# Cross-attention output stage: operand loads, raw weight buffers and weight preparation ahead of the output projection

A Trainium2 kernel in Tile, reviewed for correctness before it was run.

## The reference

~~~python
import jax, jax.numpy as jnp
from jax import lax
import numpy as np
D_MODEL = 1024
BATCH = 1
SEQ = 1024
DEPTH = 1
N_MEM = 256
D_MIX = D_MODEL
ML_HEADS = 4
ML_DH = D_MIX // 2 // ML_HEADS
ML_W = ML_HEADS * ML_DH
ML_CHUNK = 64
CONV_W = 4
FX_HEADS = 8
FX_DH = (D_MIX - ML_W) // FX_HEADS
FX_W = FX_HEADS * FX_DH
Q_BLOCK = 128
X_HEADS = 4
X_DH = D_MODEL // X_HEADS
D_FF = 4 * D_MODEL
EPS = 1e-6
IN_SIZES = (2 * ML_W, ML_W, ML_W, ML_HEADS, ML_HEADS, FX_W, FX_W, FX_W, FX_HEADS)
IN_COLS = 4 * ML_W + 2 * ML_HEADS + 3 * FX_W + FX_HEADS
kernel_name = "hymba_mlstm_fox_hybrid"
def rmsnorm(x, g):
    xf = x.astype(jnp.float32)
    y = xf * lax.rsqrt(jnp.mean(xf * xf, axis=-1, keepdims=True) + EPS)
    return (y * g.astype(jnp.float32)).astype(x.dtype)
def causal_conv(u, w, b):
    S = u.shape[1]
    up = jnp.pad(u, ((0, 0), (CONV_W - 1, 0), (0, 0)))
    out = b
    for j in range(CONV_W):
        out = out + up[:, j:j + S] * w[j]
    return out
def mlstm_chunkwise(q, k, v, ig, lf):
    B, S, H, dh = q.shape
    nc = S // ML_CHUNK
    k = k * (dh ** -0.5)
    def to_chunks(t):
        t = t.reshape((B, nc, ML_CHUNK) + t.shape[2:])
        return jnp.moveaxis(t, (1, 3), (0, 2))
    causal = jnp.tril(jnp.ones((ML_CHUNK, ML_CHUNK), dtype=bool))
    def body(carry, xs):
        C, n, m = carry
        qc, kc, vc, ic, fc = xs
        b = jnp.cumsum(fc, axis=-1)
        g = b[..., -1]
        dmat = b[..., :, None] - b[..., None, :] + ic[..., None, :]
        dmat = jnp.where(causal, dmat, -jnp.inf)
        m_inter = b + m[..., None]
        m_t = jnp.maximum(m_inter, jnp.max(dmat, axis=-1))
        scores = jnp.einsum('bhtd,bhsd->bhts', qc, kc) * jnp.exp(dmat - m_t[..., None])
        inter = jnp.exp(m_inter - m_t)
        num = (jnp.einsum('bhts,bhsd->bhtd', scores, vc)
               + inter[..., None] * jnp.einsum('bhed,bhtd->bhte', C, qc))
        den = scores.sum(-1) + inter * jnp.einsum('bhd,bhtd->bht', n, qc)
        h = num / jnp.maximum(jnp.abs(den), jnp.exp(-m_t))[..., None]
        a = g[..., None] - b + ic
        m_new = jnp.maximum(g + m, jnp.max(a, axis=-1))
        decay = jnp.exp(g + m - m_new)
        wa = jnp.exp(a - m_new[..., None])
        C_new = decay[..., None, None] * C + jnp.einsum('bhs,bhse,bhsd->bhed', wa, vc, kc)
        n_new = decay[..., None] * n + jnp.einsum('bhs,bhsd->bhd', wa, kc)
        return (C_new, n_new, m_new), h
    init = (jnp.zeros((B, H, dh, dh), jnp.float32), jnp.zeros((B, H, dh), jnp.float32),
            jnp.zeros((B, H), jnp.float32))
    _, hs = lax.scan(body, init, (to_chunks(q), to_chunks(k), to_chunks(v), to_chunks(ig), to_chunks(lf)))
    hs = jnp.moveaxis(hs, (0, 2), (1, 3))
    return hs.reshape(B, S, H, dh)
def forgetting_attention(q, k, v, lf):
    B, S, H, dh = q.shape
    nb = S // Q_BLOCK
    cT = jnp.cumsum(lf, axis=1).transpose(0, 2, 1)
    qb = q.reshape(B, nb, Q_BLOCK, H, dh).transpose(1, 0, 2, 3, 4)
    cb = cT.reshape(B, H, nb, Q_BLOCK).transpose(2, 0, 1, 3)
    kpos = jnp.arange(S)
    scale = dh ** -0.5
    def block(args):
        qi, ci, blk = args
        qpos = blk * Q_BLOCK + jnp.arange(Q_BLOCK)
        s = jnp.einsum('bqhd,bkhd->bhqk', qi, k, preferred_element_type=jnp.float32) * scale
        s = s + (ci[..., :, None] - cT[..., None, :])
        s = jnp.where(qpos[:, None] >= kpos[None, :], s, -jnp.inf)
        p = jax.nn.softmax(s, axis=-1)
        return jnp.einsum('bhqk,bkhd->bqhd', p.astype(v.dtype), v)
    out = lax.map(block, (qb, cb, jnp.arange(nb)))
    return out.transpose(1, 0, 2, 3, 4).reshape(B, S, H, dh)
def cross_attention(h, memn, w_q, w_kv, w_o):
    B, S, D = h.shape
    M = memn.shape[1]
    q = (h @ w_q).reshape(B, S, X_HEADS, X_DH)
    k, v = jnp.split(memn @ w_kv, 2, axis=-1)
    k = k.reshape(B, M, X_HEADS, X_DH)
    v = v.reshape(B, M, X_HEADS, X_DH)
    s = jnp.einsum('bqhd,bmhd->bhqm', q, k, preferred_element_type=jnp.float32) * (X_DH ** -0.5)
    p = jax.nn.softmax(s, axis=-1)
    o = jnp.einsum('bhqm,bmhd->bqhd', p.astype(v.dtype), v).reshape(B, S, D)
    return o @ w_o
def setup_inputs(seed: int = 0) -> dict:
    key = jax.random.key(seed)
    ks = jax.random.split(key, 24)
    f32 = jnp.float32
    def w(k, shape, fan_in):
        return jax.random.normal(k, shape, f32) * (fan_in ** -0.5)
    def gain(k, shape):
        return 1.0 + 0.1 * jax.random.normal(k, shape, f32)
    def small(k, shape):
        return 0.01 * jax.random.normal(k, shape, f32)
    return {
        "x": jax.random.normal(ks[0], (BATCH, SEQ, D_MODEL), f32),
        "mem": jax.random.normal(ks[1], (BATCH, N_MEM, D_MODEL), f32),
        "ln1": gain(ks[2], (DEPTH, D_MODEL)),
        "w_in": w(ks[3], (DEPTH, D_MODEL, IN_COLS), D_MODEL),
        "ml_conv_w": w(ks[4], (DEPTH, CONV_W, 2 * ML_W), CONV_W),
        "ml_conv_b": small(ks[5], (DEPTH, 2 * ML_W)),
        "ml_b_i": small(ks[6], (DEPTH, ML_HEADS)),
        "ml_b_f": 3.0 + 0.1 * jax.random.normal(ks[7], (DEPTH, ML_HEADS), f32),
        "ml_norm": gain(ks[8], (DEPTH, ML_W)),
        "fx_b_f": 3.0 + 0.1 * jax.random.normal(ks[9], (DEPTH, FX_HEADS), f32),
        "w_out": w(ks[10], (DEPTH, D_MIX, D_MODEL), D_MIX),
        "ln_x": gain(ks[11], (DEPTH, D_MODEL)),
        "ln_mem": gain(ks[12], (DEPTH, D_MODEL)),
        "w_xq": w(ks[13], (DEPTH, D_MODEL, D_MODEL), D_MODEL),
        "w_xkv": w(ks[14], (DEPTH, D_MODEL, 2 * D_MODEL), D_MODEL),
        "w_xo": w(ks[15], (DEPTH, D_MODEL, D_MODEL), D_MODEL),
        "ln2": gain(ks[16], (DEPTH, D_MODEL)),
        "w_ff1": w(ks[17], (DEPTH, D_MODEL, D_FF), D_MODEL),
        "w_ff2": w(ks[18], (DEPTH, D_FF, D_MODEL), D_FF),
        "ln_f": gain(ks[19], (D_MODEL,)),
    }
def reference(x, mem, ln1, w_in, ml_conv_w, ml_conv_b, ml_b_i, ml_b_f, ml_norm, fx_b_f, w_out,
              ln_x, ln_mem, w_xq, w_xkv, w_xo, ln2, w_ff1, w_ff2, ln_f):
    B, S, _ = x.shape
    splits = [int(v) for v in np.cumsum(IN_SIZES)[:-1]]
    for l in range(DEPTH):
        h = rmsnorm(x, ln1[l])
        z = h @ w_in[l]
        ml_qk, ml_v, ml_o, ml_i, ml_f, fx_q, fx_k, fx_v, fx_f = jnp.split(z, splits, axis=-1)
        ml_qk = jax.nn.silu(causal_conv(ml_qk, ml_conv_w[l], ml_conv_b[l]))
        mq, mk = jnp.split(ml_qk.astype(jnp.float32), 2, axis=-1)
        mq = mq.reshape(B, S, ML_HEADS, ML_DH)
        mk = mk.reshape(B, S, ML_HEADS, ML_DH)
        mv = ml_v.astype(jnp.float32).reshape(B, S, ML_HEADS, ML_DH)
        ig = ml_i.astype(jnp.float32) + ml_b_i[l].astype(jnp.float32)
        lf = jax.nn.log_sigmoid(ml_f.astype(jnp.float32) + ml_b_f[l].astype(jnp.float32))
        mh = mlstm_chunkwise(mq, mk, mv, ig, lf)
        mh = mh * lax.rsqrt(jnp.mean(mh * mh, axis=-1, keepdims=True) + EPS)
        mh = mh * ml_norm[l].astype(jnp.float32).reshape(ML_HEADS, ML_DH)
        ml_out = (mh.reshape(B, S, ML_W) * jax.nn.sigmoid(ml_o.astype(jnp.float32))).astype(x.dtype)
        fq = fx_q.reshape(B, S, FX_HEADS, FX_DH)
        fk = fx_k.reshape(B, S, FX_HEADS, FX_DH)
        fv = fx_v.reshape(B, S, FX_HEADS, FX_DH)
        flf = jax.nn.log_sigmoid(fx_f.astype(jnp.float32) + fx_b_f[l].astype(jnp.float32))
        fx_out = forgetting_attention(fq, fk, fv, flf).reshape(B, S, FX_W)
        x = x + jnp.concatenate([ml_out, fx_out], axis=-1) @ w_out[l]
        x = x + cross_attention(rmsnorm(x, ln_x[l]), rmsnorm(mem, ln_mem[l]), w_xq[l], w_xkv[l], w_xo[l])
        u = jax.nn.relu(rmsnorm(x, ln2[l]) @ w_ff1[l])
        x = x + (u * u) @ w_ff2[l]
    return rmsnorm(x, ln_f)
_drawn_inputs = setup_inputs
def setup_inputs(seed=0):
    import zlib
    import numpy as np
    out = dict(_drawn_inputs(seed))
    spreads = {}
    factors = {'ml_conv_b': 8.0,
     'ml_b_i': 64.0,
     'ml_b_f': 30.192,
     'fx_b_f': 31.696,
     'ln_x': 5.23,
     'ln_mem': 3.704}
    for name, (base, spread) in spreads.items():
        noise = np.random.default_rng([zlib.crc32(name.encode()), seed]).standard_normal(out[name].shape)
        drawn = base * np.exp(spread * noise) if base else spread * noise
        out[name] = __import__('jax').numpy.asarray(drawn.astype(out[name].dtype))
    for name, factor in factors.items():
        out[name] = (out[name] * factor).astype(out[name].dtype)
    return out
~~~

## The kernel before

This version passed the check below.

Parts that the change does not touch are left out, as marked.

~~~python
from contextlib import ExitStack, contextmanager
import numpy as np
import concourse.bass as bass
import concourse.tile as tile
from concourse import mybir
from concourse._compat import with_exitstack
F32 = mybir.dt.float32
F32R = mybir.dt.float32r
AF = mybir.ActivationFunctionType
ALU = mybir.AluOpType
PSUM = bass.MemoryType.PSUM
DRAM = bass.MemoryType.DRAM
COMPUTE = (mybir.EngineType.PE, mybir.EngineType.Activation, mybir.EngineType.DVE, mybir.EngineType.Pool)
P = 128
T = 1024
TH = 512
D = 1024
KT = D // P
NM = 256
MLH = 4
FXH = 8
FXD = 64
XH = 4
DFF = 4096
KX = 1
CA, CB = {0: (2, 2), 1: (1, 2), 2: (1, 4)}[KX]
EPS = 1e-6
BIG = 1e30
# ... lines 29 to 35 left out
def hybrid_layer(ctx: ExitStack, tc: tile.TileContext, a: dict, out: bass.AP):
    nc = tc.nc
    v, s, g = nc.vector, nc.scalar, nc.gpsimd
    pool = ctx.enter_context(tc.tile_pool(name="sb", bufs=1))
    psum = ctx.enter_context(tc.tile_pool(name="ps", bufs=1, space=PSUM))
    dram = ctx.enter_context(tc.tile_pool(name="dr", bufs=1, space=DRAM))
# ... lines 42 to 45 left out
    def sb(tag, shape, bufs, dt=F32):
        return pool.tile(shape, dt, tag=tag, name=name(tag), bufs=bufs)
    def act(dt=F32R):
        return sb("act", [P, 8, TH], 7, dt)
    def quarters(dt=F32):
        t = act(dt).rearrange("p (i a) b -> p i (a b)", i=4)
        return [t[:, i] for i in range(4)]
    BUFS = dict(a=1, b=2, c=2, d=2, e=2, f=2, p=2, y=1)
    def w4(shape=(P, 1024), dt=F32):
        t = sb("w4", [P, 1024], 5, dt)[: shape[0]]
        return t.rearrange("p (a b) -> p a b", b=shape[2]) if len(shape) == 3 else t
    def z4():
        return sb("z4", [P, T + 3], 2)
    def w2(tag, n=512, dt=F32, p=P):
        return sb("r_" + tag, [P, 512], BUFS[tag], dt)[:p, :n]
    def col(tag, n=1, bufs=3):
        return sb("c_" + tag, [P, 8], bufs)[:, :n]
    PBUFS = dict(sc=3, mm=1, m2=1, tp=2, ov=1)
    def ps_tile(tag):
        return psum.tile([P, 512], F32, tag=tag, name=name(tag), bufs=PBUFS[tag])
# ... lines 66 to 77 left out
    def const(n, shape, dt=F32):
        return pool.tile(shape, dt, tag=n, name=n, bufs=1)
# ... lines 80 to 104 left out
    def in_order():
# ... lines 106 to 109 left out
        for i in traced[start:]:
            if i.engine not in COMPUTE:
                continue
            if i.engine in last_of:
                tc.add_manual_dep(
# ... lines 115 to 126 left out
    def weight_load(src, n=1024):
        raw = sb("wr", [P, 1024], 2)[:, :n]
        last_raw[:] = [load(raw, src)]
        return raw
    def weight_parts(raw):
        n = raw.shape[1]
        hi = sb("wh", [P, 1024], 3, F32R)[:, :n]
        lo = sb("wl", [P, 1024], 3, F32R)[:, :n]
        split(hi, lo, raw)
        return hi, lo
# ... lines 137 to 176 left out
    def rsqrt_sums(acc, r, nt, parts=1, bank=None, over=None, how=rsqrt_cols):
        ps = (bank or ov_)()
        for t in range(nt):
            for e in range(parts):
# ... lines 181 to 183 left out
    rowd = dram.tile([4, T], F32, name="rowd")
    def to_row(dst, cols, n, at, bank=None):
        ps = (bank or ov_)()
        nc.tensor.transpose(ps[:n, :P], cols, ident)
        s.activation(dst[:n, :P], ps[:n, :P], AF.Copy)
# ... lines 189 to 193 left out
    def proj(w, x, tiles, kn=KT, order=None, into=None):
        wv = both(w, lambda t: t.rearrange("p (k c) -> p k c", k=kn))
        for half, n in order or [(hf, n) for n in range(tiles) for hf in range(2)]:
            ps = mm() if into is None else into
            for k in range(kn):
                mm3(ps, both(wv, lambda t: t[:, k, n * P : (n + 1) * P]), both(x[half], lambda t: t[:, k]), k == 0, k == kn - 1)
            yield n, half, ps
    VEC = {}
# ... lines 202 to 205 left out
    kxd = dram.tile([XH, P, 2, 2, NM], F32, name="kxd")
    vxd = dram.tile([XH, P, 2, 2, NM], F32, name="vxd")
    hmd = dram.tile([P, 2, KT, NM], F32, name="hmd")
# ... lines 209 to 242 left out
    def load_x(hf, k):
        load(xs[hf][k], a["x"][:, k, hf * TH : hf * TH + TH])
    raws = [sb("wr", [P, 1024], 2) for _ in range(2)]
    wg_raw = z4()[:, : KT * 16].rearrange("p (k c) -> p k c", k=KT)
    for k in range(KT):
        if k % 2 == 0:
            c = slice(k % 4 * 256, k % 4 * 256 + 512)
            load(raws[k // 4][:, c], a["w_mv"][0, k // 4, :, c])
        load_x(0, k)
        if k == 0:
# ... lines 253 to 256 left out
    GC = 16
    WV = 256 + GC
    ws = [(sb("wh", [P, 1024], 3, F32R), sb("wl", [P, 1024], 3, F32R)) for _ in range(2)] + [(w4(dt=F32R), z4()[:, :1024].bitcast(F32R))]
    ws = [both(w, lambda z: z[:, : n * WV].rearrange("p (k c) -> p k c", k=n)) for w, n in zip(ws, (3, 3, 2))]
    tiles = [[ps_tile(t)[:, :WV] for t in ts] for ts in (("mm", "tp", "m2", "tp"), ("sc", "sc", "sc"))]
# ... lines 262 to 269 left out
    def cut_w(k):
        w = both(ws[k // 3], lambda z: z[:, k % 3, :256])
        split(*w, raws[k // 4][:, k % 4 * 256 : k % 4 * 256 + 256])
    def cut_gates(i):
        w = both(ws[i], lambda z: z[:, :, 256:])
        split(*w, wg_raw[:, 3 * i : min(3 * i + 3, KT)])
    wide = [w4() for _ in range(3)]
    pairs_ = lambda hf, k: (xa, xb)[hf][:, k - 1 : k + 1].rearrange("p a b -> p (a b)")
    def square_to(t, hf, k):
        s.activation(t, pairs_(hf, k), AF.Square)
    def add_to(t, u):
        return v.tensor_tensor(out=t, in0=t, in1=u, op=ALU.add)
    small = w4()
    GW = 12
    z, e, q, lf = (small[:, i:j].rearrange("p (t c) -> p t c", c=c) for i, j, c in ((0, 128, GC), (128, 224, GW), (224, 320, GW), (320, 416, GW)))
# ... lines 285 to 345 left out
    steps, cum, rel, run = (t[:GW] for t in quarters())
    on = w4((GW, T))
    g.memset(on, 1.0)
    rows = dram.tile([MLH, T], F32, name="rows")
    left = dram.tile([MLH, TH], F32, name="left")
    gcol = const("gcol", [P, 8, MLH])
    emc = const("emc", [P, 8, MLH])
    decay = dram.tile([2, 2, GW, T], F32, name="decay")
# ... lines 354 to 377 left out
    def gate_cols():
        for dst, src in ((gcol, rel), (emc, steps)):
# ... lines 380 to 382 left out
            s.activation(dst.rearrange("p a b -> p (a b)"), tps[:, : 8 * MLH], AF.Copy if dst is gcol else AF.Exp, scale=1.0 if dst is gcol else -1.0)
        cut = (w4(dt=F32R)[:GW], w4(dt=F32R)[:GW])
        for sign in range(2):
            split(cut[0], cut[1], cum, 1.0 - 2.0 * sign)
# ... lines 387 to 400 left out
    def conv_silu(n, hi, lo):
        w = weights(a["w_in"][n])
        z = z4()
        g.memset(z[:, 0:3], 0.0)
        for _, hf, ps in proj(w, h, 1):
            v.tensor_tensor(out=z[:, 3 + hf * TH : 3 + hf * TH + TH], in0=ps, in1=row[:, hf * TH : hf * TH + TH], op=ALU.mult)
        y = z4()[:, :T]
        cw = VEC["conv_w"] + 4 * n
        v.tensor_scalar(out=y, in0=z[:, 0:T], scalar1=vec[:, cw : cw + 1], scalar2=vec[:, VEC["conv_b"] + n : VEC["conv_b"] + n + 1], op0=ALU.mult, op1=ALU.add)
# ... lines 410 to 416 left out
    def carried(hd, y):
# ... lines 418 to 429 left out
        for j in range(4):
            for t in (kl, kh):
                nc.tensor.matmul(ps[:, 0:256], t[:, j * P : (j + 1) * P], mv_of(hd, j), start=j == 0 and t is kl, stop=j == 3 and t is kh)
        c32 = w2("c", P)
        s.activation(c32, ps[:, P : 2 * P], AF.Copy)
# ... lines 435 to 451 left out
    mix = dram.tile([2, 2, P, KT, TH], F32, name="mix")
    facd = dram.tile([MLH, T], F32, name="facd")
# ... lines 454 to 519 left out
    fqk = dram.tile([2, 2, 4, P, T], F32, name="fqk")
# ... lines 521 to 529 left out
    fvd = dram.tile([FXH, P, 8, 2 * FXD], F32, name="fvd")
# ... lines 531 to 535 left out
    def ml_project(hd):
        qk = quarters(F32R) if hd % 2 else [w4(dt=F32R) for _ in range(4)]
        q, k = qk[:2], qk[2:]
        yk = conv_silu(MLH + hd, *k)
# ... lines 540 to 546 left out
        sums = carry(hd, q, yq, *state)
        og = w4()
        for _, hf, ps in proj(weights(a["w_in"][8 + hd]), h, 1):
            o = og[:, hf * TH : hf * TH + TH]
# ... lines 551 to 582 left out
    def fx_step():
        if coming:
            dst, src = coming.pop(0)
            load(dst.bitcast(F32), src)
    masks = []
    def mask():
        while masks:
            nc.tensor.matmul(masks.pop(0), identb, causal, start=False, stop=True)
    class Tile:
        def __init__(self, hd, i, pt):
# ... lines 593 to 626 left out
    class Values:
# ... lines 628 to 636 left out
        def cut(self):
# ... lines 638 to 641 left out
            else:
                t = w4(dt=F32R)
                self.p = t[:, :TH], t[:, TH:]
            ph, pl = self.p
# ... lines 646 to 649 left out
        def add(self):
            c0 = min(self.d0 * P, 256)
            for t in self.p[::-1]:
                nc.tensor.matmul(self.ov[:, c0:], self.fv[:, self.j], t[:, c0:], start=self.j == 0 and t is self.p[1], stop=self.last and t is self.p[0])
    om = {}
    def fx_close(hd, hf, ov):
# ... lines 656 to 667 left out
    def score_parts():
        for hd in range(FXH):
            for hf in range(2):
# ... lines 671 to 673 left out
                else:
                    t = [w4((P, 2, TH)) for _ in range(2)]
                    rooms[hd, hf] = [t[d // 2][:, d % 2, : (1 + d) * P] for d in range(4)]
                for d in range(4):
# ... lines 678 to 682 left out
    def fv_load(hd):
        t = w4((P, 8, P), F32R)
        load(t.bitcast(F32), fvd[hd])
        return t
    def value_steps():
        fvs = {0: fv_load(0)}
        for hd in range(FXH):
            for hf in range(2):
# ... lines 691 to 693 left out
                del rooms[hd, hf]
                if hf == 0 and hd + 1 < FXH:
                    fvs[hd + 1] = fv_load(hd + 1)
            del fvs[hd]
    x1d = dram.tile([2, P, KT, TH], F32, name="x1d")
# ... lines 699 to 703 left out
    def mix_tile(k, hf):
        t = z4()[:, :T].bitcast(F32R).rearrange("p (e c) -> p e c", e=2)
        for p_ in range(2):
            load(t[:, p_].bitcast(F32), mix[hf, p_, :, k])
# ... lines 708 to 750 left out
    def out_unit(hf, n):
        def run(ws):
            if n == 0 and hf == 0 or n == 4 and hf == 0:
                mixes[n // 4] = mix_load(0, MLH, n // 4) + [mix_tile(k, n // 4) for k in range(MLH, MLH + KX)]
            x = rotate("p", "b", "a", "p", "b")
# ... lines 756 to 765 left out
    units = []
    for n in range(XH):
        units += [key_unit(2 * n), value_unit(n), key_unit(2 * n + 1)]
    units += [out_unit(hf, n) for hf in range(2) for n in range(KT)]
    sources = [(u, src) for u, (srcs, _) in enumerate(units) for src in srcs]
    raws_, cuts_, halves = [], {}, [0]
    def raw_load():
        n = len(raws_)
        if n < len(sources):
            src = sources[n][1]
            raw = sb("wr", [P, 1024], 2)[:, : src.shape[-1]]
            last_raw[:] = [load(raw, src)]
            raws_.append(raw)
    def cut_half():
# ... lines 780 to 782 left out
        if e == 0:
            cuts_.setdefault(sources[n][0], []).append(tuple(sb(t, [P, 1024], 3, F32R)[:, :c] for t in ("wh", "wl")))
        hi, lo = cuts_[sources[n][0]][-1]
        c = slice(e * c // 2, (e + 1) * c // 2)
# ... lines 787 to 791 left out
    def cut_for(u, most=99):
        while most and halves[0] < 2 * len(sources) and sources[halves[0] // 2][0] <= u:
            cut_half()
            most -= 1
    now = [0]
    def filler():
        for u, (srcs, run) in enumerate(units):
            now[0] = u
            cut_for(u)
            yield from run(cuts_.pop(u))
    parts, steps_, fill = score_parts(), value_steps(), filler()
    scored, exped, adds, ended = [], [], [], []
    spent = [0.0]
    LAG, LEAD_ = 2, 13
    stores, topped = [], []
    def slot(values, until):
        with in_order():
# ... lines 809 to 811 left out
            while ended:
                fx_close(*ended[0])
                hd, hf, _ = ended.pop(0)
                if hd % 2:
                    stores.append((hd, hf, True))
# ... lines 817 to 819 left out
            mask()
            while adds and not closing and len(adds) >= (LAG if x else 1):
                y = adds.pop(0)
                y.add()
                if y.last:
# ... lines 825 to 837 left out
            while exped:
                exped.pop(0).scale()
            exped.extend(t for t, e in exps if e == len(t.parts) - 1)
            fx_step()
# ... lines 842 to 845 left out
            late.extend(filter(None, [f() for f in todo_]))
            if stores and stores[0][2]:
                stores[0] = (*stores[0][:2], False)
            elif stores:
                fx_store(*stores.pop(0)[:2])
            while spent[0] < until:
                step = next(fill, None)
# ... lines 853 to 858 left out
            n, e = divmod(halves[0], 2)
            if until and n < len(sources) and (e or sum(u >= now[0] for u, _ in sources[:n]) < 3):
                cut_half()
        return x
# ... lines 863 to 876 left out
    RATE, DELAY = 3.6, 3
    n = 0
    while slot(True, max(n - DELAY, 0) * RATE):
        n += 1
        if n == 2:
            cut_for(0)
    while adds or late or ended or stores:
        n += 1
        slot(False, (n - DELAY) * RATE)
    for step in fill:
        n, e = divmod(halves[0], 2)
        if n < len(sources) and (e or sum(u >= now[0] for u, _ in sources[:n]) < 3):
            cut_half()
        if step[1]:
            (step[2]() or (lambda: None))()
    banks[:] = ["mm", "tp", "m2", "tp"]
    mix_fx = [mix_load(MLH + KX, KT, 0)]
    h2 = []
    mix_done = []
    for hf in range(2):
        hi, lo = act(), act()
        acc = w2("b")
        def full_sink(n, hf, ps):
            t = rotate("p", "d", "e")
            with tc.issue_after(last_raw[0].ins):
                got = load(t, x1d[hf, :, n])
            if hf == 0 and n == 1:
                with tc.issue_after(got.ins):
                    mix_fx.append(mix_load(MLH + KX, KT, 1))
# ... lines 906 to 908 left out
            square_sum(acc, t, n == 0)
            if hf == 1 and n == KT - 3:
                mix_done.append(done)
            if hf and n == 2:
                rsqrt_sums(acc0, rcol[:, 0:4], 4)
            if hf and n == 4:
                row_second(0)
        def row_second(hf):
            at = slice(hf * TH, hf * TH + TH)
            to_row(row[:, at], rcol[:, 4 * hf : 4 * hf + 4], 4, rowd[2:3, at])
        out_proj(a["w_out_b"], mix_fx[hf], hf, full_sink)
        h2.append((hi, lo))
        acc0 = acc
    def cross_head(hd, hf):
        q = []
        for kk in range(2):
            t = [rotate(*tags).bitcast(F32R) for tags in ((("b",), ("c",)), (("p",), ("a", "y")))[kk]]
            for _, _, ps in proj(weights(a["w_xq"][2 * hd + kk]), h2, 1, order=[(hf, 0)], into=ps_tile(("mm", "m2")[kk])):
                split(*t, ps, 1.0 / 16.0)
            q.append(t)
        kx, vx = w4(dt=F32R), w4(dt=F32R)
        with tc.issue_after(mix_done[0].ins):
            load(kx.bitcast(F32), kxd[hd].rearrange("p e k c -> p (e k c)"))
            load(vx.bitcast(F32), vxd[hd].rearrange("p e m c -> p (e m c)"))
        kx, vx = (t.rearrange("p (e k c) -> p e k c", e=2, k=2) for t in (kx, vx))
        vx_parts = (vx[:, 0], vx[:, 1])
        pts = [(w2("d", dt=F32R), w2("e", dt=F32R)) for _ in range(2)]
        pr = (w4() if hf and hd == XH - 1 else z4()[:, :T]).rearrange("p (i c) -> p i c", i=4)
        den, rden, mxc = col("den", 4), col("rden", 4), col("mx", 4)
        sps = [sc().rearrange("p (i c) -> p i c", i=2) for _ in range(2)]
        for i in range(4):
            sp = sps[i // 2]
            for kk in range(2):
                mm3(sp[:, i % 2], both(q[kk], lambda z: z[:, i * P : (i + 1) * P]), (kx[:, 0, kk], kx[:, 1, kk]), kk == 0, kk == 1)
            if i % 2:
                v.tensor_reduce(out=mxc[:, i - 1 : i + 1], in_=sp, axis=mybir.AxisListType.X, op=ALU.max, negate=True)
                v.tensor_tensor(out=mxc[:, i - 1 : i + 1], in0=mxc[:, i - 1 : i + 1], in1=rcol[:, 4 * hf + i - 1 : 4 * hf + i + 1], op=ALU.mult)
        for i in range(4):
            s.activation(pr[:, i], sps[i // 2][:, i % 2], AF.Exp, bias=mxc[:, i : i + 1], scale=rcol[:, 4 * hf + i : 4 * hf + i + 1], accum_out=den[:, i : i + 1])
        v.reciprocal(rden, den)
        for i in range(4):
            g.tensor_scalar(out=pr[:, i], in0=pr[:, i], scalar1=rden[:, i : i + 1], scalar2=1.0, op0=ALU.mult, op1=ALU.mult)
        yield
        for m in range(2):
            ps = tp()
            for i in range(4):
                nc.tensor.transpose(ps[:, i * P : (i + 1) * P], pr[:, i, m * P : (m + 1) * P], ident)
            split(*pts[m], ps)
        for kk in range(2):
            n = 2 * hd + kk
            ov = ov_()
            for m in range(2):
                mm3(ov, both(vx_parts, lambda z: z[:, m, kk * P : (kk + 1) * P]), pts[m], m == 0, m == 1)
            o_sink(n, hf, ov)
    x2d = dram.tile([P, KT // 2, 2, 2, TH], F32, name="x2d")
    ys, free = [{}, {}], []
    def y_next(n, hf):
        if not free:
            i = len(ys[0]) + len(ys[1])
            if i < 10:
                x = w4()
                free.extend((x[:, :TH], x[:, TH:]))
            else:
                free.append(w2("def"[(i - 10) % 3]))
        ys[hf][n] = free.pop(0)
    NB = 8
    ORDER = ("11", "t1", "t3", "t2", "21", "t4", "22")
    right = [dram.tile([7, P, 2, 2, TH], F32, name=f"right{b}") for b in range(NB - 1)]
    plain = dram.tile([4, P, 2, 2, TH], F32, name="plain")
    cycle = ("sc", "mm", "tp", "sc", "m2", "tp", "sc", "ov")
    def bank():
        turn[0] += 1
        return ps_tile(cycle[turn[0] % 8])
    def sub(out_, x, y, by=v):
        by.tensor_tensor(out=out_, in0=x, in1=y, op=ALU.subtract)
    def h_tile():
        t = act()
        return t[:, 0:4], t[:, 4:8]
    H = {}
    XP = XH
    def raw_pair(p_, n0, n1):
        raws = [z4()[:, :1024] if p_ % 2 == 0 and p_ >= 0 or p_ % 2 and p_ < 0 else sb("wr", [P, 1024], 2) for _ in range(2)]
        for raw, n in zip(raws, (n0, n1)):
            load(raw, a["w_ff1" if p_ >= 0 else "w_xo"][n])
        return raws
    todo = {2 * b + k: (b, k, 4 * b + k, 4 * b + 2 + k) for b in range(NB) for k in range(2)}
    todo.update({p_ - XP: (0, 0, 2 * p_, 2 * p_ + 1) for p_ in range(XP)})
    cuts = {}
    def left_up(p_, group):
        if group == 0:
            raws[p_] = raw_pair(p_, *todo[p_][2:])
        r1, r2 = raws[p_]
        x11, x12, x21, x22 = r1[:, :TH], r1[:, TH:], r2[:, :TH], r2[:, TH:]
        hi, lo = (sb(t, [P, 1024], 3, F32R) for t in ("wh", "wl"))
        if group < 2:
            split(hi, lo, (r1, r2)[group])
        else:
            for c, x in ((slice(0, TH), x12), (slice(TH, 2 * TH), thirds.pop(p_))):
                split(hi[:, c], lo[:, c], x)
        if group == 0:
            h22, l22 = (w2(t, dt=F32R) for t in ("bc" if p_ > 1 else "cc" if p_ % 2 else "ay"))
            split(h22, l22, x22)
            cuts[p_, 4] = both((h22, l22), lambda t: t.rearrange("p (k c) -> p k c", k=4))
            by = g
            s3 = thirds[p_] = w2("e") if p_ > 1 else x11
            sub(s3, x11, x21, by)
            by.tensor_tensor(out=x21, in0=x21, in1=x22, op=ALU.add)
            sub(x22, x22, s3, by)
            sub(x12, x12, x22, by)
        for e in range(2):
            cuts[p_, ((1, 2), (5, 6), (3, 7))[group][e]] = both((hi, lo), lambda t: t[:, e * TH : e * TH + TH].rearrange("p (k c) -> p k c", k=4))
        if group == 2:
            del raws[p_]
    raws, thirds = {}, {}
    RIGHTS = {1: "11", 2: "21", 5: "t1", 6: "t2", 3: "22", 7: "t3", 4: "t4"}
    NP = 2 * NB
    both_of = lambda p_, order=RIGHTS: [(q_, i) for i in order for q_ in (p_, p_ + 1)]
    xo_jobs = [(p_, i) for p_ in (-4, -3) for i in (1, 2, 5)] + both_of(-XP, (6, 3, 7, 4)) + both_of(2 - XP, (1, 2, 5, 6, 7, 4, 3))
    jobs = xo_jobs + both_of(0)
    for p_ in range(2, NP - 1):
        jobs += [(p_, i) for i in (1, 5, 6, 2)] + ([(p_ - 1, 4)] if p_ > 2 else []) + [(p_, 3), (p_, 7)]
    jobs += [(NP - 1, 1), (NP - 1, 6), (NP - 2, 4)] + [(NP - 1, i) for i in (5, 7, 2, 3, 4)]
    GROUP = {1: 0, 2: 0, 5: 1, 6: 1, 7: 2, 3: 2}
    first = {}
    for at, (p_, i) in enumerate(jobs):
        if i in GROUP:
            first.setdefault((p_, GROUP[i]), at)
    prep = sorted(first, key=first.get)
    LEAD = 5
    def prepare(at):
        while prep and first[prep[0]] <= at + LEAD:
            left_up(*prep.pop(0))
    def cut_h(c, hf, ks=range(4)):
        k0 = 4 if c in ("21", "22", "t4") else 0
        for k in ks:
            ins = split(H[c][0][:, k], H[c][1][:, k], ys[hf][k0 + k])
        return ins
    O = {}
    od = {c: dram.tile([4, P, TH], F32, name="od_" + c) for c in ("11", "12", "21", "22", "t1", "t2")}
    def o_cut(c, k, x):
        if k == 0:
            O[c] = h_tile()
        split(O[c][0][:, k], O[c][1][:, k], x)
    def o_sink(n, hf, ov):
        k = n % 4
        o = w2("f")
        s.activation(o, ov, AF.Copy)
        load(od[f"{n // 4 + 1}{hf + 1}"][k], o)
        if hf == 0:
            o_cut("21" if n > 3 else "11", k, o)
            return
        w = w4()
        old, new = w[:, :TH], w[:, TH:]
        load(old, od["t1" if n > 3 else "11"][k])
        c = "t2" if n > 3 else "t1"
        if n > 3:
            o_cut("22", k, o)
        sub(new, o, old)
        load(od[c][k], new)
        o_cut(c, k, new)
    def o_late(c, k):
        x, y = w2("d"), w2("e")
        for t, of in ((x, {"t3": "22", "t4": "21"}[c]), (y, {"t3": "12", "t4": "t2"}[c])):
            load(t, od[of][k])
        return c, k, x, y
    def o_late_cut(c, k, x, y):
        sub(x, x, y, g)
        o_cut(c, k, x)
    accs = [w2("b") for _ in range(2)]
    inv = gcol.rearrange("p a b -> p (a b)")[:, :8]
    def norm_factors(hf):
        ps = bank()
        sum_cols(ps[:, 0:4], accs[hf], 4)
        c = slice(4 * hf, 4 * hf + 4)
        v.tensor_scalar(out=inv[:, c], in0=ps[:, 0:4], scalar1=1.0 / D, scalar2=EPS, op0=ALU.mult, op1=ALU.add)
        for _ in range(2):
            v.tensor_tensor(out=inv[:, c], in0=inv[:, c], in1=rcol[:, c], op=ALU.mult)
    summed = [0, 0]
    def x2_done(n, hf):
        t = ys[hf][n]
        load(x2d[:, n // 2, n % 2, hf], t)
        square_sum(accs[hf], t, summed[hf] == 0, add=g if summed[hf] % 2 else v, tag="p")
        summed[hf] += 1
        v.scalar_tensor_tensor(out=t, in0=t, scalar=vec[:, VEC["ln2"] + n : VEC["ln2"] + n + 1], in1=row[:, hf * TH : hf * TH + TH], op0=ALU.mult, op1=ALU.mult)
    xo_banks = ["mm", "m2", "sc", "sc", "sc", "tp", "mm", "m2", "tp", "ov", "sc", "sc"]
    class OutPair:
        def __init__(self, p_):
            self.n = todo[p_][2]
            for n in (self.n, self.n + 1):
                for hf in range(2):
                    y_next(n, hf)
                    load(ys[hf][n], x1d[hf, :, n])
        def run(self, i, l):
            n = self.n
            r = O[RIGHTS[i]]
            at_ = {1: "a", 2: "a", 5: "c", 3: "c", 6: "b", 7: "b", 4: "b"}[i]
            if i in (1, 5, 6):
                setattr(self, at_, ps_tile(xo_banks.pop(0)))
            ps = getattr(self, at_)
            for k in range(4):
                mm3(ps, both(l, lambda t: t[:, k]), both(r, lambda t: t[:, k]), i in (1, 5, 6) and k == 0, k == 3, True)
            if i == 1:
                p1 = w2("p")
                s.activation(p1, ps, AF.Copy)
                for n_, hf in ((n + 1, 1), (n, 1), (n + 1, 0)):
                    g.tensor_tensor(out=ys[hf][n_], in0=p1, in1=ys[hf][n_], op=ALU.add)
                return
            n_, hf = {2: (n, 0), 5: (n + 1, 1), 6: (n, 1), 3: (n, 1), 7: (n + 1, 1), 4: (n + 1, 0)}[i]
            y = ys[hf][n_]
            v.tensor_tensor(out=y, in0=ps, in1=y, op=ALU.add)
            if i not in (5, 6):
                x2_done(n_, hf)
    outs = {}
    def out_job(at):
        prepare(at)
        p_, i = jobs[at]
        if p_ not in outs:
            outs[p_] = OutPair(p_)
        outs[p_].run(i, cuts.pop((p_, i)))
    def second(k):
        sub(ys[0][k], ys[1][4 + k], ys[0][k], g)
        cut_h("t2", 0, (k,))
    def third(k):
        sub(ys[1][k], ys[1][4 + k], ys[1][k], g)
        cut_h("t3", 1, (k,))
    def fourth(k):
        sub(ys[0][4 + k], ys[0][4 + k], ys[0][k], g)
        cut_h("t4", 0, (k,))
    NX, LAST = len(xo_jobs), 4
    for hf in range(2):
        for hd in range(XH):
            steps = cross_head(hd, hf)
            next(steps)
            if hf and hd == XH - 1:
                for at in range(LAST):
                    out_job(at)
            for _ in steps:
                pass
            if hf == 0 and hd < 2:
                (row_second(1) if hd else rsqrt_sums(acc0, rcol[:, 4:8], 4))
    order_late = [(c, k) for c in ("t3", "t4") for k in range(4)]
    for at in range(LAST, NX):
        out_job(at)
        if 4 <= at < 12:
            o_late_cut(*o_late(*order_late[at - 4]))
        p_, i = jobs[at]
        if p_ == -1:
            if i == 1:
                H["11"] = h_tile()
                cut_h("11", 0)
            elif i == 2:
                H["t1"] = h_tile()
                for k in range(4):
                    sub(ys[0][k], ys[1][k], ys[0][k], g)
                    cut_h("t1", 0, (k,))
            elif i == 5:
                H["21"] = h_tile()
                cut_h("21", 0, (0, 2))
            elif i == 4:
                cut_h("21", 0, (1, 3))
    H.update({c: h_tile() for c in ("t2", "22", "t3", "t4")})
    rest = [lambda k=k: second(k) for k in range(4)] + [lambda k=k: cut_h("22", 1, (k,)) for k in range(4)] + [lambda k=k: third(k) for k in range(4)] + [lambda k=k: fourth(k) for k in range(4)]
    def squared(x, y):
        s.activation(x, y, AF.Relu)
        s.activation(x, x, AF.Square)
    unused = []
    class Pair:
        def __init__(self, p_):
            self.p_ = p_
            self.u, self.t = {}, {}
        def add(self, out_, ps, x):
            v.tensor_tensor(out=out_, in0=ps, in1=x, op=ALU.add)
        def run(self, i, l):
            r = H[RIGHTS[i]]
            at_ = {1: "a", 2: "a", 5: "c", 3: "c", 6: "b", 7: "b", 4: "b"}[i]
            if i in (1, 5, 6):
                setattr(self, at_, bank())
            ps = getattr(self, at_)
            for k in range(4):
                mm3(ps, both(l, lambda t: t[:, k]), both(r, lambda t: t[:, k]), i in (1, 5, 6) and k == 0, k == 3, True)
            u = self.u
            if i == 1:
                self.p1 = w2("p") if self.p_ > 1 else row[:, TH * (self.p_ % 2) :][:, :TH]
                s.activation(self.p1, ps, AF.Copy)
            elif i == 2:
                u["11"] = rotate("a", "y") if self.p_ > 1 else w2("p")
                squared(u["11"], ps)
            elif i == 5:
                if self.p_ == NP - 1:
                    u["22"] = unused.pop()
                else:
                    t = w4()
                    u["22"], self.t1 = t[:, :TH], t[:, TH:]
                    if self.p_ == NP - 2:
                        unused.append(self.t1)
                self.add(u["22"], ps, self.p1)
            elif i in (6, 3):
                if "12" not in u:
                    u["12"] = w2("f")
                    self.add(u["12"], ps, self.p1)
                else:
                    self.add(u["12"], ps, u["12"])
                    squared(u["12"], u["12"])
            elif i == 7:
                self.add(u["22"], ps, u["22"])
                squared(u["22"], u["22"])
            elif i == 4:
                u["21"] = self.p1
                self.add(u["21"], ps, u["21"])
                squared(u["21"], u["21"])
    def put(dst, x):
        hi = w2("d", dt=F32R)
# ... lines 1221 to 1223 left out
    def put_right(b, k, pair, last):
        u, t1, t = pair.u, pair.t1, pair.t
        u11, u12, u22 = (u[c] for c in ("11", "12", "22"))
        to = lambda c: [right[b][ORDER.index(c), :, p_, k] for p_ in range(2)]
        def one():
            sub(t1, u12, u11)
            load(to("11")[1], u11)
        def two():
            x = w4()
            t[2], t[4] = x[:, :TH], x[:, TH:]
            sub(t[2], u22, t1)
            sub(u12, u22, u12, g)
            load(to("t1")[1], t1)
        def four():
            sub(t[4], t[2], u["21"])
            put(to("21"), u["21"])
        if last:
# ... lines 1241 to 1246 left out
    def left(src):
        q = sb("wr", [P, 1024], 2)
        after[0] = load(q, src)
        q = q.rearrange("p (q c) -> p q c", q=4)
        q21, q11, q12, q22 = (q[:, i] for i in range(4))
        sums = z4()[:, :1024].rearrange("p (q c) -> p q c", q=4)
        s1, s2, s3, s4 = (sums[:, i] for i in range(4))
        for o, x, y, op in ((s1, q21, q22, ALU.add), (s2, s1, q11, ALU.subtract), (s3, q11, q21, ALU.subtract), (s4, s2, q12, ALU.subtract)):
            g.tensor_tensor(out=o, in0=x, in1=y, op=op)
        hq, lq = (w4(dt=F32R)[:, :768].rearrange("p (q c) -> p q c", q=3) for _ in range(2))
        split(hq, lq, q[:, 1:])
        hs, ls = (sb(t, [P, 1024], 3, F32R).rearrange("p (q c) -> p q c", q=4) for t in ("wh", "wl"))
        split(hs, ls, sums)
        f = lambda hi, lo, i: both((hi, lo), lambda t: t[:, i].rearrange("p (k c) -> p k c", k=2))
# ... lines 1261 to 1263 left out
    def stretch(n):
        x = x2d[:, n // 2, n % 2].rearrange("p h c -> p (h c)")
        if not held:
            held.append(w4())
            load(held[0], x)
        else:
            t = held.pop()
            v.tensor_tensor(out=t, in0=t, in1=row, op=ALU.mult)
            load(x, t)
# ... lines 1273 to 1275 left out
    for at, (p_, i) in enumerate(jobs[NX:]):
        prepare(NX + at)
        for _ in range(2):
            if rest and at:
                rest.pop(0)()
        if at in (3, 6):
            norm_factors(at // 6)
        if at == 30:
            to_row(row, inv, 8, rowd[3:4], bank)
        if at > 31 and at % 8 in (0, 7) and stretches:
            stretch(stretches[0])
            if at % 8 == 7:
                stretches.pop(0)
        if at == len(jobs) - NX - 3:
            lefts = left(a["w_ff2q"][0, 0])
        for _ in range(2 if len(later) > 5 else 1):
            if later:
                later.pop(0)()
        pair = pairs.setdefault(p_, Pair(p_))
        pair.run(i, cuts.pop((p_, i)))
        b, k = todo[p_][:2]
        if i in (7, 4) and b < NB - 1:
            later += put_right(b, k, pair, i == 4)
        elif i == 4:
# ... lines 1300 to 1304 left out
    SEVEN = (1, 5, 7, 6, 2, 4, 3)
# ... lines 1306 to 1316 left out
    def split_whole():
        while whole:
            hi, lo = whole.pop(0)
            split(hi, lo, lo.bitcast(F32))
    x2 = []
# ... lines 1322 to 1338 left out
    for at, (b, m) in enumerate(steps):
# ... lines 1340 to 1356 left out
        for i, of, y, op in ((1, 1, x22, ALU.add), (5, 5, x22, ALU.add), (7, 7, x22, ALU.add), (6, 6, x22, ALU.add), (2, 1, x11, ALU.add), (4, 5, x21, ALU.subtract), (3, 7, x12, ALU.subtract)):
# ... lines 1358 to 1360 left out
            for k in range(2):
                mm3(ps, both(now[i], lambda t: t[:, k]), both(r_now[i], lambda t: t[:, k]), of == i and k == 0, k == 1, True)
            v.tensor_tensor(out=y, in0=y, in1=ps, op=op)
        if b == NB - 2:
# ... lines 1365 to 1373 left out
    def last_weights(i):
# ... lines 1375 to 1377 left out
        else:
            w[i] = w4(dt=F32R), w4(dt=F32R)
            split(*w[i], raw)
        w[i] = both(w[i], lambda t: t.rearrange("p (k c) -> p k c", k=4))
# ... lines 1382 to 1410 left out
    def part(at, hf, c0, c1):
# ... lines 1412 to 1415 left out
        for n in range(KT):
# ... lines 1417 to 1423 left out
            if n > 1:
                next(ending, None)
            if n == KT - 1 and parts == 2:
                s.activation(acc[:, wid:], y, AF.Square)
            else:
                square_sum(acc[:, :wid], y, n == 0, add=g if at and n < 6 else v)
            s.activation(y, y, AF.Copy, scale=vec[:, VEC["ln_f"] + n :][:, 0:1])
        ending = finish(acc, hf, c0, wid, parts, at == 2)
# ... lines 1432 to 1473 left out
def kernel(**inputs):
# ... lines 1475 to 1478 left out
    aps = {n: nc.dram_tensor(n, x.shape, mybir.dt.from_np(x.dtype), kind="ExternalInput").ap() for n, x in arrays.items()}
    out = nc.dram_tensor("out", [P, KT, T], F32, kind="ExternalOutput").ap()
# ... lines 1481 to 1486 left out
~~~

## The change

The change shortens the seam between the last cross-attention head and the Strassen-style output projection. It prepares the first left-operand group before the last head starts, so its weight loads and splits overlap that head's attention. To make room it swaps which buffer family holds the raw `w_xo` pairs, so even pairs use `z4` and odd pairs use `wr`. It also loads the old halves in `o_sink` two at a time into one `w4` tile instead of taking a `w4` per call.

~~~diff
--- before.py
+++ after.py
@@ -986,9 +986,9 @@
         return t[:, 0:4], t[:, 4:8]
     H = {}
     XP = XH
     def raw_pair(p_, n0, n1):
-        raws = [z4()[:, :1024] if p_ % 2 == 0 and p_ >= 0 or p_ % 2 and p_ < 0 else sb("wr", [P, 1024], 2) for _ in range(2)]
+        raws = [sb("wr", [P, 1024], 2) if p_ % 2 else z4()[:, :1024] for _ in range(2)]
         for raw, n in zip(raws, (n0, n1)):
             load(raw, a["w_ff1" if p_ >= 0 else "w_xo"][n])
         return raws
     todo = {2 * b + k: (b, k, 4 * b + k, 4 * b + 2 + k) for b in range(NB) for k in range(2)}
@@ -1043,8 +1043,9 @@
         for k in ks:
             ins = split(H[c][0][:, k], H[c][1][:, k], ys[hf][k0 + k])
         return ins
     O = {}
+    halves_of = lambda x: (x[:, :TH], x[:, TH:])
     od = {c: dram.tile([4, P, TH], F32, name="od_" + c) for c in ("11", "12", "21", "22", "t1", "t2")}
     def o_cut(c, k, x):
         if k == 0:
             O[c] = h_tile()
@@ -1056,17 +1057,20 @@
         load(od[f"{n // 4 + 1}{hf + 1}"][k], o)
         if hf == 0:
             o_cut("21" if n > 3 else "11", k, o)
             return
-        w = w4()
-        old, new = w[:, :TH], w[:, TH:]
-        load(old, od["t1" if n > 3 else "11"][k])
+        if k % 2 == 0:
+            olds[:] = halves_of(w4())
+            for e in range(2):
+                load(olds[e], od["t1" if n > 3 else "11"][k + e])
+        new = olds[k % 2]
         c = "t2" if n > 3 else "t1"
         if n > 3:
             o_cut("22", k, o)
-        sub(new, o, old)
+        sub(new, o, new)
         load(od[c][k], new)
         o_cut(c, k, new)
+    olds = []
     def o_late(c, k):
         x, y = w2("d"), w2("e")
         for t, of in ((x, {"t3": "22", "t4": "21"}[c]), (y, {"t3": "12", "t4": "t2"}[c])):
             load(t, od[of][k])
@@ -1136,8 +1140,10 @@
         cut_h("t4", 0, (k,))
     NX, LAST = len(xo_jobs), 4
     for hf in range(2):
         for hd in range(XH):
+            if hf and hd == XH - 1:
+                left_up(*prep.pop(0))
             steps = cross_head(hd, hf)
             next(steps)
             if hf and hd == XH - 1:
                 for at in range(LAST):
~~~

## The check

The check is the build for the chip, then a run in the instruction-level simulator with its race detector on. The run must end, and the outputs must be finite and agree with the reference within bounds. The ways it can end:

A. it passes
B. a data race: two accesses to the same memory (SBUF, PSUM or DRAM) that nothing orders, a PSUM bank conflict among them
C. a semaphore race: a wait that different increments can meet, or an increment or clear that is not ordered with a wait and can change what the wait sees
D. deadlock or hang: instructions wait on each other for ever, whether the build finds the cycle, the simulator stops, or the run times out
E. NaN or inf turns up in an output or on the way
F. wrong values: finite, but they differ from the reference by more than the check allows
G. a read of memory that was never written or still holds another tile's data, or an access out of bounds
H. the build refuses the kernel: no space, an operand or instruction that the hardware rules do not allow, or a check of the builder such as low-precision accumulation
I. the chip stops the program with an error

## The review, before the run

**What now runs first.** `prep` is sorted by first use. `jobs[0]` is `(-4, 1)`, so `prep[0]` is `(-4, 0)`. The new `left_up(*prep.pop(0))` therefore runs `left_up(-4, 0)` before `next(steps)` starts `cross_head(3, 1)`. Previously it ran inside `out_job(0)`, after the head's query and score work had been written.

**Tags `a` and `y` (least trust).** `left_up(-4, 0)` executes `h22, l22 = (w2(t, dt=F32R) for t in ("bc" if p_ > 1 else "cc" if p_ % 2 else "ay"))`. For p_ = -4 this gives "ay". `BUFS` has `a=1` and `y=1`, so both single slots are taken.

The pair is stored as `cuts[p_, 4]` and read only by job `(-4, 4)`. Counting `jobs`:
- Indices 0–5 are `(-4,1) (-4,2) (-4,5) (-3,1) (-3,2) (-3,5)`.
- `both_of(-XP, (6, 3, 7, 4))` follows, so `(-4, 4)` is index 12.

`cross_head(3, 1)` then builds its second query operand with `(("p",), ("a", "y"))[...]`. One of its parts is `rotate("a", "y")`. The body of `rotate` is not shown, but whichever of the two tags it returns is already held by `h22` or `l22`. Tiles of one tag are first written in code order, so this query tile must wait for job 12.

Job 12 multiplies by `O[RIGHTS[4]]`, which is `O["t4"]`, over all four k. `O["t4"]` comes from `o_late("t4", k)`, which loads `od["21"][k]` and `od["t2"][k]`. Entries `t2` k = 2 and 3 are stored by `o_sink(6, 1)` and `o_sink(7, 1)`. Those are the outputs of `cross_head(3, 1)` itself.

The chain closes: query split → release of `a`/`y` → job 12 → `O["t4"]` → `od["t2"][2..3]` → head 3's attention → query split. Reordering cannot break it, because every link is a data dependence or a slot release. In the old order the query tile was written and consumed by the score matmuls first, and `h22`/`l22` followed. `Pair.run` shows the same care: it uses `rotate("a", "y")` only for `p_ > 1`, where `h22`/`l22` sit in "bc".

**`z4` and `wr`.** `pr` in the last head uses `w4`, so two `z4` slots can hold pair -4 during it. Pair -4 frees them after group 2, prepared at job 3 (first use 8, `LEAD` 5). Pair -2 wants them at job 9. Pair -3 and the query weights share `wr` without a cycle. Safe.

**`wh`/`wl`.** Three slots each. Group `(-4, 0)` holds one until jobs 0 and 1, which need only `O["11"]` and `O["21"]` from hf = 0. The head's two query weights use the others. No cycle.

**`olds`.** The paired loads read `od["11"][k+1]`, written for hf = 0, or `od["t1"][k+1]`, written for n ≤ 3 before n = 4. `sub(new, o, new)` is elementwise in place and keeps the sign. `olds` is bound before `o_sink` is called. The values are unchanged.

**`w4`, 5 slots.** At the end of the last head, four `ys` tiles and `vx` fill the tag. `olds` takes `vx`'s slot after the n = 7 matmuls. Two `f` buffers let `ov` drain meanwhile, so this is no worse than before.

**PSUM and engine rules.** Bank allocation, matmul flags and operand types are untouched. DRAM hand-offs through `od` are still Tile-tracked tiles.

**Numerics.** The same splits and products are computed. Nothing is left unwritten.

A slot cycle of this kind is found when the kernel is built, before any simulated instruction.

A 7%, B 1%, C 0.5%, D 88%, E 0.5%, F 1%, G 1%, H 0.8%, I 0.2%

Forecast: D

## The result

The version deadlocked.

~~~text
DeadlockException: Deadlock detected!
Tile wr_1667_8857 (needed by I-8859, InstDMACopy from kernel.py::992) is waiting for a slot of tag 'wr' of pool 'sb' (bufs=2); all of that tag's slots are held by wr_1614_8544, wr_1615_8545.
Tile r_c_1619_8553 (needed by I-8555, InstTensorTensor from kernel.py::98) is waiting for a slot of tag 'r_c' of pool 'sb' (bufs=2); all of that tag's slots are held by r_c_1589_8420, r_c_1618_8552.
Tile z4_1659_8817 (needed by I-8819, InstDMACopy from kernel.py::992) is waiting for a slot of tag 'z4' of pool 'sb' (bufs=2); all of that tag's slots are held by z4_1582_8403, z4_1658_8816.
Tile r_y_1595_8455 (needed by I-8488, InstTensorScalarPtr from kernel.py::101) is waiting for a slot of tag 'r_y' of pool 'sb' (bufs=1); all of that tag's slots are held by r_y_1587_8412.
Tile m2_1626_8604 (needed by I-8605, InstMatmult from kernel.py::138) is waiting for a slot of tag 'm2' of pool 'ps' (bufs=1); all of that tag's slots are held by m2_1599_8462.
Tile r_p_1632_8643 (needed by I-8644, InstActivation from kernel.py::1116) is waiting for a slot of tag 'r_p' of pool 'sb' (bufs=2); all of that tag's slots are held by r_p_1594_8454, r_p_1625_8583.
If the tiles on a line above must be live at the same time, raise bufs= for their tag or give some of them another tag.
  line 1487, in kernel: with tile.TileContext(nc, schedule_with_timeline_sim=True) as tc:
~~~

## The repair

A later version passed the same check. Against the failing version:

~~~diff
--- before.py
+++ after.py
@@ -980,18 +980,19 @@
         turn[0] += 1
         return ps_tile(cycle[turn[0] % 8])
     def sub(out_, x, y, by=v):
         by.tensor_tensor(out=out_, in0=x, in1=y, op=ALU.subtract)
     def h_tile():
         t = act()
         return t[:, 0:4], t[:, 4:8]
     H = {}
     XP = XH
+    halves_of = lambda x: (x[:, :TH], x[:, TH:])
     def raw_pair(p_, n0, n1):
         raws = [sb("wr", [P, 1024], 2) if p_ % 2 else z4()[:, :1024] for _ in range(2)]
         for raw, n in zip(raws, (n0, n1)):
             load(raw, a["w_ff1" if p_ >= 0 else "w_xo"][n])
         return raws
     todo = {2 * b + k: (b, k, 4 * b + k, 4 * b + 2 + k) for b in range(NB) for k in range(2)}
     todo.update({p_ - XP: (0, 0, 2 * p_, 2 * p_ + 1) for p_ in range(XP)})
     cuts = {}
     def left_up(p_, group):
@@ -1000,19 +1001,19 @@
         r1, r2 = raws[p_]
         x11, x12, x21, x22 = r1[:, :TH], r1[:, TH:], r2[:, :TH], r2[:, TH:]
         hi, lo = (sb(t, [P, 1024], 3, F32R) for t in ("wh", "wl"))
         if group < 2:
             split(hi, lo, (r1, r2)[group])
         else:
             for c, x in ((slice(0, TH), x12), (slice(TH, 2 * TH), thirds.pop(p_))):
                 split(hi[:, c], lo[:, c], x)
         if group == 0:
-            h22, l22 = (w2(t, dt=F32R) for t in ("bc" if p_ > 1 else "cc" if p_ % 2 else "ay"))
+            h22, l22 = halves_of(w4(dt=F32R)) if p_ == -XP else (w2(t, dt=F32R) for t in ("bc" if p_ > 1 else "cc" if p_ % 2 else "ay"))
             split(h22, l22, x22)
             cuts[p_, 4] = both((h22, l22), lambda t: t.rearrange("p (k c) -> p k c", k=4))
             by = g
             s3 = thirds[p_] = w2("e") if p_ > 1 else x11
             sub(s3, x11, x21, by)
             by.tensor_tensor(out=x21, in0=x21, in1=x22, op=ALU.add)
             sub(x22, x22, s3, by)
             sub(x12, x12, x22, by)
         for e in range(2):
@@ -1038,19 +1039,18 @@
     def prepare(at):
         while prep and first[prep[0]] <= at + LEAD:
             left_up(*prep.pop(0))
     def cut_h(c, hf, ks=range(4)):
         k0 = 4 if c in ("21", "22", "t4") else 0
         for k in ks:
             ins = split(H[c][0][:, k], H[c][1][:, k], ys[hf][k0 + k])
         return ins
     O = {}
-    halves_of = lambda x: (x[:, :TH], x[:, TH:])
     od = {c: dram.tile([4, P, TH], F32, name="od_" + c) for c in ("11", "12", "21", "22", "t1", "t2")}
     def o_cut(c, k, x):
         if k == 0:
             O[c] = h_tile()
         split(O[c][0][:, k], O[c][1][:, k], x)
     def o_sink(n, hf, ov):
         k = n % 4
         o = w2("f")
         s.activation(o, ov, AF.Copy)
@@ -1092,22 +1092,21 @@
         t = ys[hf][n]
         load(x2d[:, n // 2, n % 2, hf], t)
         square_sum(accs[hf], t, summed[hf] == 0, add=g if summed[hf] % 2 else v, tag="p")
         summed[hf] += 1
         v.scalar_tensor_tensor(out=t, in0=t, scalar=vec[:, VEC["ln2"] + n : VEC["ln2"] + n + 1], in1=row[:, hf * TH : hf * TH + TH], op0=ALU.mult, op1=ALU.mult)
     xo_banks = ["mm", "m2", "sc", "sc", "sc", "tp", "mm", "m2", "tp", "ov", "sc", "sc"]
     class OutPair:
         def __init__(self, p_):
             self.n = todo[p_][2]
-            for n in (self.n, self.n + 1):
-                for hf in range(2):
-                    y_next(n, hf)
-                    load(ys[hf][n], x1d[hf, :, n])
+            for k, hf in ((0, 0), (1, 1), (0, 1), (1, 0)):
+                y_next(self.n + k, hf)
+                load(ys[hf][self.n + k], x1d[hf, :, self.n + k])
         def run(self, i, l):
             n = self.n
             r = O[RIGHTS[i]]
             at_ = {1: "a", 2: "a", 5: "c", 3: "c", 6: "b", 7: "b", 4: "b"}[i]
             if i in (1, 5, 6):
                 setattr(self, at_, ps_tile(xo_banks.pop(0)))
             ps = getattr(self, at_)
             for k in range(4):
                 mm3(ps, both(l, lambda t: t[:, k]), both(r, lambda t: t[:, k]), i in (1, 5, 6) and k == 0, k == 3, True)
@@ -1132,19 +1131,19 @@
     def second(k):
         sub(ys[0][k], ys[1][4 + k], ys[0][k], g)
         cut_h("t2", 0, (k,))
     def third(k):
         sub(ys[1][k], ys[1][4 + k], ys[1][k], g)
         cut_h("t3", 1, (k,))
     def fourth(k):
         sub(ys[0][4 + k], ys[0][4 + k], ys[0][k], g)
         cut_h("t4", 0, (k,))
-    NX, LAST = len(xo_jobs), 4
+    NX, LAST = len(xo_jobs), 3
     for hf in range(2):
         for hd in range(XH):
             if hf and hd == XH - 1:
                 left_up(*prep.pop(0))
             steps = cross_head(hd, hf)
             next(steps)
             if hf and hd == XH - 1:
                 for at in range(LAST):
                     out_job(at)
~~~

## Which parts matter

Each of these was run through the same check:

- the repair without its part at lines 1047 to 1047 (from `halves_of = lambda x: (x[:, :TH], x[:, TH:])`) of the failing version: passed the check
- the repair without its part at lines 1101 to 1104 (from `for n in (self.n, self.n + 1):`) of the failing version: passed the check
- only the part of the repair at lines 989 to 989 (from `def raw_pair(p_, n0, n1):`) of the failing version: deadlocked, as before
- only the part of the repair at lines 1009 to 1009 (from `h22, l22 = (w2(t, dt=F32R) for t in ("bc" if p_ > 1 else "cc" if p_ % `) of the failing version: deadlocked, as before
- only the part of the repair at lines 1101 to 1104 (from `for n in (self.n, self.n + 1):`) of the failing version: deadlocked, as before
- only the part of the repair at lines 1141 to 1141 (from `NX, LAST = len(xo_jobs), 4`) of the failing version: deadlocked, as before

## Why

**The lines.** The new `left_up(*prep.pop(0))` runs group `(-4, 0)` before `steps = cross_head(hd, hf)` for head 3, half 1. In that group, `h22, l22` take tags "ay" for p_ = -4. `BUFS` gives `a` and `y` one slot each, and only job `(-4, 4)`, index 12 of `jobs`, reads the pair.

**Code order, counted by tile number.** Taking one number per tile:
- `left_up(-4, 0)`: two `z4` 1582–1583, `wh`/`wl` 1584–1585, `a` 1586, `y` 1587.
- The head's first query: `b` 1588, `c` 1589, weights 1590–1592, `mm` 1593.
- Its second query: `p` 1594, `y` 1595, weights 1596–1598, `m2` 1599.

So holder `r_y_1587` is `l22`, and the later waiter `r_y_1595` is the second part of the second query. The body of `rotate` is left out, but `h22` held `a` as well, so either choice was blocked.

**The cycle.**
- `r_y_1595` waits for job 12 to release `r_y_1587`.
- Job 12 reads `O["t4"]`, whose `o_late` loads `od["t2"][k]`.
- Entries k = 2 and 3 are stored by `o_sink(6, 1)` and `o_sink(7, 1)`, the outputs of this same head.
- Those outputs need its scores, and the scores need `r_y_1595`.

**The other lines follow from it.** Counting on:
- `m2_1626` is job 2's bank. It waits for `m2_1599`, which the query split has not finished reading.
- `r_c_1619`, from `left_up(-3, 0)`, waits for `r_c_1589`, which the score matmuls still need.
- `r_p_1632` is job 3's `p1`. It waits for `r_p_1594` (the query) and `r_p_1625` (job 0's `p1`). The second is probably held because the `ys` tiles that `p1` is added into are `w4` tiles. Those come after `pr` in code order, and `pr` is not written until the scores exist.
- `z4_1659` is the second raw of pair -2. It waits for `z4_1582`, which group `(-4, 2)` still reads.
- `wr_1667` waits for 1614 and 1615, the raws of pair -3.

**The repair.** `halves_of(w4(dt=F32R)) if p_ == -XP` takes the parked pair out of `a`/`y` and opens this cycle. Alone it still deadlocked. The message of that run is not shown, but a count explains it:
- With `LAST` = 4, job 3 builds `OutPair(-3)` inside the head's gap. The tag must then hold the parked pair until job 12 and four `ys` tiles that stay live, which is all five `w4` slots.
- `olds` for n = 6 comes later in code order and finds none. Job 12 needs `olds` through `od["t2"]`.

`LAST` = 3 moves `OutPair(-3)` behind the head's `o_sink` calls, so `olds` gets its slot first. `LAST` = 3 alone also deadlocked, since "ay" is untouched.

Together these two lines cure the fault, as the run without the `y_next` part shows (it also had `halves_of` moved); they change slots and order, not the check. The repair without the reordered `y_next` loop passed, so that part is not needed. Moving `halves_of` is neutral: adding the earlier definition alone deadlocked, and keeping the later one as well passed.

**Not settled.** The repair without `LAST` = 3 but with the `y_next` reorder was not run. Nor was the `w4` line plus `LAST` = 3 with `halves_of` left where it was; by the code it should pass, because `left_up` is first called below that definition.

## On a chip

Nothing would reach a chip: the exception is raised at the `TileContext` line while slots are assigned, so no program exists to run. The checker is not being over-strict, since with these slots and this code order the data dependences close a circle that no timing opens; the Trainium skill, "Debugging Trainium Hangs", names an unsatisfiable set of dependencies or waits as a usual cause of a hang. This rests on the tool message and the code.

## The review in hindsight

The review was right, and for the right reason. The deciding step was to ask when the early tiles are let go. It found that `cuts[p_, 4]` is read only by job `(-4, 4)`, counted that job to index 12, and followed `O["t4"]` through `od["t2"][k]` back to `o_sink(6, 1)` and `o_sink(7, 1)` of the head about to start.

It also placed the two tiles in code order, parked pair first and query tile second. Not knowing the body of `rotate` was closed by noting that both `a` and `y` were held. The tool printed `r_y_1595` waiting on `r_y_1587`, exactly that pair.

Its `w4` count, "four `ys` tiles and `vx` fill the tag", was also correct for this version. The same count shows that the tag has no slot to spare, which explains why moving the parked pair into `w4` was not enough without `LAST` = 3. No real flaw stands out.

## What to carry to other kernels

When a preparation call is moved earlier, list every tile it takes and find each tile's last reader, not just its first. If a one-slot tile is held until a step that needs the result of code now written after the call, and producing that result takes another tile of the same tag, the build deadlocks. Before moving such a tile to another tag, count that tag's long-lived tiles across the whole span: here the `w4` move alone still deadlocked, and each run of it that passed also had `LAST` lowered.
